# A change to a kernel

A Trainium2 kernel in Tile. Each change is traced through the code before it is run; then its result is given, and at the end why.

## The inputs

From the reference program:

~~~python
D_MODEL = 2048
BATCH = 1
SEQ = 256
DEPTH = 2
DEC_BATCH = 8
DEC_SEQ = 4
PAST_LEN = 2048
PAGE_SIZE = 128
N_MIXERS = 2
N_CONV_LAYERS = (DEPTH + 1) // 2
N_SSM_LAYERS = DEPTH // 2
N_META = 16
D_CONV = D_MODEL
CONV_WIDTH = 3
SSM_GROUP_WIDTH = 16
SSM_GROUPS = D_MODEL // SSM_GROUP_WIDTH
SSM_STATE = 64
D_FF = 4 * D_MODEL
NORM_EPS = 1e-6
kernel_name = "hybrid_shortconv_s5_decoder_step"
~~~

The reference program's inputs, by name, type and shape:

~~~text
x_prompt: float32 [1, 256, 2048]
x_sample: float32 [8, 4, 2048]
state_conv: float32 [1, 8, 2, 2048]
state_ssm_re: float32 [1, 8, 128, 64]
state_ssm_im: float32 [1, 8, 128, 64]
meta_tokens: float32 [16, 2048]
norm_mixer: float32 [2, 2048]
norm_mlp: float32 [2, 2048]
norm_final: float32 [2048]
conv_w_in: float32 [1, 2048, 6144]
conv_w: float32 [1, 3, 2048]
conv_w_out: float32 [1, 2048, 2048]
ssm_lambda_re: float32 [1, 128, 64]
ssm_lambda_im: float32 [1, 128, 64]
ssm_log_step: float32 [1, 128]
ssm_b_re: float32 [1, 128, 64, 16]
ssm_b_im: float32 [1, 128, 64, 16]
ssm_c_re: float32 [1, 128, 16, 64]
ssm_c_im: float32 [1, 128, 16, 64]
ssm_d: float32 [1, 2048]
ssm_glu_w_a: float32 [1, 2048, 2048]
ssm_glu_w_b: float32 [1, 2048, 2048]
mlp_w_up: float32 [2, 2048, 8192]
mlp_w_down: float32 [2, 8192, 2048]
~~~

## The kernel

This version passes the check below. Parts that the changes do not touch are left out, as marked.

~~~python
import math
from contextlib import ExitStack
import concourse.bass as bass
import concourse.tile as tile
from concourse import mybir
from concourse.masks import make_identity
F32 = mybir.dt.float32
F32R = mybir.dt.float32r
I32 = mybir.dt.int32
AF = mybir.ActivationFunctionType
ALU = mybir.AluOpType
PSUM = bass.MemoryType.PSUM
DRAM = bass.MemoryType.DRAM
P = 128
D = 2048
DFF = 8192
NT = D // P
NK = 76
NP = 68
NS = 8
NM = 4
NL = NK - NM
N0 = 4 * NK
N1 = 4 * NL
EPS = 1e-6
LOOK = 2
NRAW = 4
PARTS = (6, 10)
NPHASE1 = 4
class WeightStream:
    def __init__(self, nc, pool, slots):
        self.nc, self.pool, self.slots = nc, pool, slots
        self.raw, self.split = {}, {}
        self.idx = 0
        self.ndma = 0
        self.nprep = 0
    def dma_to(self, n):
        while self.ndma < min(n, len(self.slots)):
            r = self.pool.tile([P, 2, 512], F32, tag="raw", name="raw", bufs=NRAW)
            self.nc.sync.dma_start(out=r, in_=self.slots[self.ndma][0])
            self.raw[self.ndma] = r
            self.ndma += 1
    def prep_to(self, n):
        while self.nprep < min(n, len(self.slots)):
            i = self.nprep
            self.dma_to(i + 1)
            r = self.raw.pop(i)
            hi = self.pool.tile([P, 2, 512], F32R, tag="whi", name="whi", bufs=3)
            lo = self.pool.tile([P, 2, 512], F32R, tag="wlo", name="wlo", bufs=3)
            self.nc.scalar.activation(out=hi, in_=r, func=AF.Copy)
            eng = self.nc.gpsimd if self.slots[i][1] == "pool" else self.nc.vector
            eng.tensor_tensor(out=lo, in0=r, in1=hi.bitcast(F32), op=ALU.subtract)
            self.split[i] = (hi, lo)
            self.nprep += 1
    def take(self):
        i = self.idx
        self.prep_to(i + LOOK + 1)
        self.dma_to(i + LOOK + 1 + NRAW)
        self.idx += 1
        return self.split.pop(i)
def build(ctx, tc, I, O, dbg=None):
    nc = tc.nc
    V, S, G, T = nc.vector, nc.scalar, nc.gpsimd, nc.tensor
    cp = ctx.enter_context(tc.tile_pool(name="cp", bufs=1))
    wp = ctx.enter_context(tc.tile_pool(name="wp", bufs=1))
    rp = ctx.enter_context(tc.tile_pool(name="rp", bufs=1))
    tp = ctx.enter_context(tc.tile_pool(name="tp", bufs=2))
    pp = ctx.enter_context(tc.tile_pool(name="pp", bufs=1, space=PSUM))
    dp = ctx.enter_context(tc.tile_pool(name="dp", bufs=1, space=DRAM))
    ctx.enter_context(tc.manual_schedule())
    def psum():
        return pp.tile([P, 512], F32, tag="ps", name="ps", bufs=7)
    def psum1():
        return pp.tile([P, 512], F32, tag="px", name="px", bufs=1)
    slots = []
    def wslot(w, k0, c0, eng="dve"):
        slots.append((w[k0 * P:(k0 + 2) * P, c0:c0 + 512].rearrange("(t p) c -> p t c", p=P), eng))
    def wgroup(w, kts, c0, eng="dve"):
        for k0 in range(kts[0], kts[-1] + 1, 2):
            wslot(w, k0, c0, eng)
    KALL = list(range(NT))
    K1 = list(range(PARTS[0]))
    K2 = list(range(PARTS[0], NT))
    def wmlp(l):
        up, down = I["mlp_w_up"][l], I["mlp_w_down"][l]
        for f in range(9):
            if f < 8:
                for mg in range(2):
                    wgroup(up, KALL, f * 1024 + mg * 512)
            if f > 0:
                for mg in range(4):
                    wgroup(down, list(range((f - 1) * 8, f * 8)), mg * 512)
# ... lines 93 to 107 left out
    W = WeightStream(nc, wp, slots)
    tasks = []
    bg = []
    heavy = [True]
    def later(fn, delay=1, front=False):
        if front:
            i = 0
            while i < len(tasks) and tasks[i][2]:
                i += 1
            tasks.insert(i, (W.idx + delay, fn, True))
        else:
            tasks.append((W.idx + delay, fn, False))
    pend = []
    def run_pend():
        p = pend[:]
        pend.clear()
        for f in reversed(p):
            f()
    def pop_tasks(n):
        run_pend()
        if tasks and tasks[0][2] and tasks[0][0] <= W.idx:
            tasks.pop(0)[1]()
            if heavy[0]:
                return
        k = 0
        i = 0
        while i < len(tasks) and k < n:
            if not tasks[i][2] and tasks[i][0] <= W.idx:
                tasks.pop(i)[1]()
                k += 1
            else:
                i += 1
    def flush():
        while tasks or pend:
            run_pend()
            if tasks:
                tasks.pop(0)[1]()
    def group(kts, rhs, n, rate=1, fast=False):
        ps = [psum() for _ in range(4)]
        def mm(m, kk, si, hi, lo):
            xh, xl = rhs(kts[si + kk])
            o = ps[m][:, :n]
            wh, wl = hi[:, kk, m * P:(m + 1) * P], lo[:, kk, m * P:(m + 1) * P]
            T.matmul(out=o, lhsT=wh, rhs=xh, start=si == 0 and kk == 0, stop=False)
            T.matmul(out=o, lhsT=wh, rhs=xl, start=False, stop=False)
            T.matmul(out=o, lhsT=wl, rhs=xh, start=False, stop=si + 2 >= len(kts) and kk == 1)
        for si in range(0, len(kts), 2):
            while si == 0 and len(tasks) > 3 and tasks[3][2]:
                tasks.pop(0)[1]()
            hi, lo = W.take()
            if si + 2 >= len(kts):
                order = [(m, kk) for m in range(4) for kk in range(2)]
            else:
                order = [(m, kk) for kk in range(2) for m in range(4 if si else 3)]
                if si == 0:
                    order += [(3, 0), (3, 1)]
            for m, kk in order[:4]:
                mm(m, kk, si, hi, lo)
            pop_tasks(rate)
            for m, kk in order[4:]:
                mm(m, kk, si, hi, lo)
            if len(tasks) > 5 or fast:
                pop_tasks(rate)
            else:
                run_pend()
            if bg:
                f = bg.pop(0)
                if f is not None:
                    f()
        return ps
    ident = cp.tile([P, P], F32, name="ident")
    ones = cp.tile([P, P], F32, name="ones")
    pv = cp.tile([P, P], F32, name="pv")
    a4 = cp.tile([P, 4, 64], F32, name="a4")
    h = cp.tile([P, NT, N0], F32, name="h")
    acc = cp.tile([P, N0], F32, name="acc")
    rstd = cp.tile([P, N0], F32, name="rstd")
    rstd2 = cp.tile([P, N0], F32, name="rstd2")
    one1 = cp.tile([P, 1], F32, name="one1")
    MIX, MLP, FIN, CONV = 0, 32, 64, 80
    def pcol(base, t):
        return pv[:, base + t:base + t + 1]
    V.memset(one1, 1.0)
    V.memset(ones, 1.0)
    make_identity(nc, ident)
    wc = tp.tile([P, 1], F32, tag="warm", name="wc")
    S.activation(out=wc, in_=one1, func=AF.Sqrt)
    xin = rp.tile([P, 2 * 8 * N0], F32, tag="HID", name="xin", bufs=2)
    xin2 = rp.tile([P, 2 * 8 * N0], F32, tag="HID", name="xin2", bufs=2)
    xc = [xin[:, 0:4096].rearrange("p (j c) -> p j c", j=4), xin2[:, 0:4096].rearrange("p (j c) -> p j c", j=4)]
    big = rp.tile([P, 12000], F32, tag="BIG", name="big")
    vyr = rp.tile([P, 2112], F32, tag="VYR", name="vyr")
    past = big[:, 6400:6656].rearrange("p (t r) -> p t r", t=NT)
    ncv = big[:, 6656:6944].rearrange("p (t r) -> p t r", t=NT)
    meta = I["meta_tokens"].rearrange("(k j) d -> k j d", j=4)
    xpr = I["x_prompt"][0].rearrange("(k j) d -> k j d", j=4)
    xsm = I["x_sample"]
    prow = xin[:, 4096:4096 + P]
    prow2 = xin[:, 4096 + P:4096 + 2 * P]
    def load_xp(c, n):
        nc.sync.dma_start(out=xc[c // 1024][NM:NP, :, c % 1024:c % 1024 + n], in_=xpr[:, :, c:c + n])
    load_xp(0, 256)
    nc.sync.dma_start(out=prow[0:32], in_=I["norm_mixer"].rearrange("l (t p) -> (l t) p", p=P))
    W.dma_to(1)
    load_xp(256, 256)
    load_xp(512, 512)
    W.dma_to(2)
    load_xp(1024, 512)
    W.dma_to(3)
    load_xp(1536, 512)
    W.dma_to(NRAW)
    for hf in range(2):
        G.dma_start(out=xc[hf][0:NM], in_=meta[:, :, hf * 1024:hf * 1024 + 1024])
        G.dma_start(out=xc[hf][NP:NK], in_=xsm[:, :, hf * 1024:hf * 1024 + 1024])
    G.dma_start(out=prow2[0:32], in_=I["norm_mlp"].rearrange("l (t p) -> (l t) p", p=P))
    G.dma_start(out=prow2[32:48], in_=I["norm_final"].rearrange("(t p) -> t p", p=P))
    G.dma_start(out=prow2[48:96], in_=I["conv_w"][0].rearrange("w (t p) -> (w t) p", p=P))
    scv = big[:16, 4096:4096 + D]
    for b in range(2):
        G.dma_start(out=scv[b * NS:(b + 1) * NS, :], in_=I["state_conv"][0][:, b, :])
    def cols(ap, n):
        v = ap.rearrange("p (j k) -> p j k", j=4)
        return v[:, :, v.shape[2] - n // 4:]
    def square_acc(t, n, eng=None):
        hv, av = cols(h[:, t, :], n), cols(acc[:, :n], n)
        if t == 0:
            S.activation(out=av, in_=hv, func=AF.Square)
            return
        sq = tp.tile([P, N0], F32, tag="sq", name="sq")
        S.activation(out=cols(sq[:, :n], n), in_=hv, func=AF.Square)
        pend.append(lambda: (eng or V).tensor_tensor(out=acc[:, :n], in0=acc[:, :n], in1=sq[:, :n], op=ALU.add))
    def norm_tile(x, t, n, base, eng=None):
        square_acc(t, n, eng)
        hv = cols(h[:, t, :], n)
        xh, xl = cols(x[:, 0, t, :n], n), cols(x[:, 1, t, :n], n)
        g = pcol(base, t)
        S.activation(out=xh, in_=hv, func=AF.Copy, scale=g)
        pend.append(lambda: V.scalar_tensor_tensor(out=xl, in0=hv, scalar=g, in1=xh.bitcast(F32),
                                                   op0=ALU.mult, op1=ALU.subtract))
    def rsqrt_from(ps, s, y, out, then=None):
        V.tensor_scalar(out=s, in0=ps, scalar1=1.0 / D, scalar2=EPS, op0=ALU.mult, op1=ALU.add)
        S.activation(out=out, in_=s, func=AF.Sqrt)
        def rest():
            V.reciprocal(out=y, in_=out)
            V.tensor_tensor(out=out, in0=y, in1=y, op=ALU.mult)
            V.scalar_tensor_tensor(out=out, in0=out, scalar=-0.5, in1=s, op0=ALU.mult, op1=ALU.mult)
            V.scalar_tensor_tensor(out=out, in0=out, scalar=1.5, in1=y, op0=ALU.add, op1=ALU.mult)
            if then is not None:
                then()
        pend.append(rest)
    def make_rstd(n, then=None):
        ps = psum1()
        T.matmul(out=ps[:, :n], lhsT=ones, rhs=acc[:, :n], start=True, stop=True)
        s = tp.tile([P, N0], F32, tag="sq", name="ns")
        y = tp.tile([P, N0], F32, tag="sq", name="ny")
        rsqrt_from(ps[:, :n], s[:, :n], y[:, :n], rstd[:, :n], then)
    xs = rp.tile([P, 2, NT, N0], F32R, tag="XS", name="xs")
    def params():
        ps = psum1()
        T.transpose(out=ps[:, :32], in_=prow[:32], identity=ident[:32, :32])
        V.tensor_copy(out=pv[:, :32], in_=ps[:, :32])
    def params2():
        ps = psum1()
        T.transpose(out=ps[:, :96], in_=prow2[:96], identity=ident[:96, :96])
        pend.append(lambda: V.tensor_copy(out=pv[:, 32:], in_=ps[:, :96]))
    def load_x(t, ps):
        for j in range(4):
            T.transpose(out=ps[:, j * NK:(j + 1) * NK],
                        in_=xc[t // 8][:NK, j, (t % 8) * P:(t % 8 + 1) * P], identity=ident[:NK, :NK])
        def copy():
            V.tensor_copy(out=h[:, t, :], in_=ps[:, :N0])
            norm_tile(xs, t, N0, MIX, G)
        pend.append(copy)
    for t in range(2):
        load_x(t, psum())
    params()
    run_pend()
    W.prep_to(1)
    for t in range(2, 6):
        load_x(t, psum())
        run_pend()
    W.prep_to(2)
    for t in range(6, 8):
        load_x(t, psum())
        run_pend()
    for t in range(8, NT):
        later(lambda t=t: load_x(t, psum1()), 1)
    later(params2, 7)
    def load_past():
        ps = psum1()
        for t in range(NT):
            T.transpose(out=ps[:, t * 16:(t + 1) * 16], in_=scv[:, t * P:(t + 1) * P], identity=ident[:16, :16])
        pend.append(lambda: V.tensor_copy(out=past, in_=ps[:, :256].rearrange("p (t r) -> p t r", t=NT)))
    def rstd_conv():
        make_rstd(N0, lambda: V.tensor_tensor(out=rstd2, in0=rstd, in1=rstd, op=ALU.mult))
    d_wk = dp.tile([2, 64, P, 64], F32, name="d_wk")
    d_c = dp.tile([2, 64, P, 16], F32, name="d_c")
    d_m1 = dp.tile([NT, 2, 64, 4, 2, 64], F32, name="d_m1")
    d_m2 = dp.tile([NT, 2, 64, 4, 2, 64], F32, name="d_m2")
    d_t = dp.tile([4, 16, P, 4, 16], F32, name="d_t")
    def prep_tasks():
        L = []
        st = {}
        LOG2E = 1.4426950408889634
        LN2H, LN2L = 0.693359375, -2.12194440e-4
        MAGIC = 12582912.0
        TWO_PI_A, TWO_PI_B = 6.28125, 1.9340515136718750e-3
        TWO_PI_C = 2 * math.pi - TWO_PI_A - TWO_PI_B
        EXPC = [1.0 / math.factorial(k) for k in range(9)]
        def nat(i, n=64):
            return st["vy"][:, i * 64:i * 64 + n]
        def t_alloc():
            st["vy"] = rp.tile([P, 2112], F32, tag="VYR", name="nat")
            st["big"] = rp.tile([P, 12000], F32, tag="BIG", name="prep")
            bg_ = st["big"]
            G.dma_start(out=nat(0), in_=I["ssm_lambda_re"][0])
            G.dma_start(out=nat(1), in_=I["ssm_lambda_im"][0])
            G.dma_start(out=nat(2, 1), in_=I["ssm_log_step"].rearrange("o g -> g o"))
            G.dma_start(out=nat(30, 16), in_=I["ssm_d"][0].rearrange("(g c) -> g c", c=16))
            G.dma_start(out=bg_[:, 0:1024], in_=I["ssm_b_re"][0].rearrange("g p c -> g (p c)"))
            G.dma_start(out=bg_[:, 1024:2048], in_=I["ssm_b_im"][0].rearrange("g p c -> g (p c)"))
        L.append(t_alloc)
        L += [None] * 3
        def vexp(x, out, ta, tb, tcc):
            V.tensor_scalar(out=ta, in0=x, scalar1=-87.0, scalar2=88.0, op0=ALU.max, op1=ALU.min)
            V.tensor_scalar(out=tb, in0=ta, scalar1=LOG2E, scalar2=MAGIC, op0=ALU.mult, op1=ALU.add)
            V.tensor_scalar(out=tb, in0=tb, scalar1=-MAGIC, scalar2=None, op0=ALU.add)
            V.scalar_tensor_tensor(out=ta, in0=tb, scalar=-LN2H, in1=ta, op0=ALU.mult, op1=ALU.add)
            V.scalar_tensor_tensor(out=ta, in0=tb, scalar=-LN2L, in1=ta, op0=ALU.mult, op1=ALU.add)
            V.tensor_scalar(out=tcc, in0=ta, scalar1=EXPC[8], scalar2=None, op0=ALU.mult)
            for k in range(7, 0, -1):
                V.scalar_tensor_tensor(out=tcc, in0=tcc, scalar=EXPC[k], in1=ta, op0=ALU.add, op1=ALU.mult)
            V.tensor_scalar(out=tcc, in0=tcc, scalar1=1.0, scalar2=None, op0=ALU.add)
            V.tensor_scalar(out=tb.bitcast(I32), in0=tb, scalar1=127.0, scalar2=8388608.0, op0=ALU.add, op1=ALU.mult)
            V.tensor_tensor(out=out, in0=tcc, in1=tb, op=ALU.mult)
        def t_exp():
            vexp(nat(2, 1), nat(3, 1), nat(4, 1), nat(5, 1), nat(6, 1))
            V.tensor_scalar(out=nat(7), in0=nat(0), scalar1=nat(3, 1), scalar2=None, op0=ALU.mult)
            vexp(nat(7), nat(24), nat(4), nat(5), nat(6))
        def t_trig():
# ... lines 348 to 354 left out
            V.tensor_scalar(out=r, in0=r, scalar1=-3.1415925, scalar2=3.1415925, op0=ALU.max, op1=ALU.min)
            S.activation(out=nat(25), in_=r, func=AF.Sin)
            V.scalar_tensor_tensor(out=n_, in0=r, scalar=-1.0, in1=r, op0=ALU.mult, op1=ALU.max)
            V.tensor_scalar(out=n_, in0=n_, scalar1=-1.0, scalar2=math.pi / 2, op0=ALU.mult, op1=ALU.add)
            S.activation(out=nat(26), in_=n_, func=AF.Sin)
        def cmul(o, a, b):
            t = nat(4)
            G.tensor_tensor(out=nat(o), in0=nat(a), in1=nat(b), op=ALU.mult)
            G.tensor_tensor(out=t, in0=nat(a + 1), in1=nat(b + 1), op=ALU.mult)
            G.tensor_tensor(out=nat(o), in0=nat(o), in1=t, op=ALU.subtract)
            G.tensor_tensor(out=nat(o + 1), in0=nat(a), in1=nat(b + 1), op=ALU.mult)
            G.tensor_tensor(out=t, in0=nat(a + 1), in1=nat(b), op=ALU.mult)
            G.tensor_tensor(out=nat(o + 1), in0=nat(o + 1), in1=t, op=ALU.add)
        def t_abar():
# ... lines 369 to 381 left out
            V.tensor_tensor(out=nat(7), in0=nr, in1=li, op=ALU.mult)
            V.tensor_tensor(out=nat(6), in0=nat(6), in1=nat(7), op=ALU.subtract)
            V.tensor_tensor(out=nat(17), in0=nat(6), in1=nat(27), op=ALU.mult)
        def t_pow():
            cmul(10, 8, 8)
            cmul(12, 10, 8)
            cmul(14, 10, 10)
            for n in range(1, 4):
                cmul(16 + 2 * n, 14 + 2 * n, 8)
        def t_a4():
            ps = psum1()
            for ri in range(2):
                T.transpose(out=ps[:64, ri * P:(ri + 1) * P], in_=nat(14 + ri), identity=ident)
            T.transpose(out=ps[:16, 256:256 + P], in_=nat(30, 16), identity=ident)
            V.tensor_copy(out=nat(28, P)[:16], in_=ps[:16, 256:256 + P])
            for g2 in range(2):
                sl = slice(g2 * 64, g2 * 64 + 64)
                re = ps[:64, 0:P].rearrange("p (q g) -> p q g", g=2)[:, :, g2]
                im = ps[:64, P:2 * P].rearrange("p (q g) -> p q g", g=2)[:, :, g2]
# ... lines 401 to 405 left out
        def t_w(ri, tau):
            bg_ = st["big"]
            b = [bg_[:, x * 1024:(x + 1) * 1024].rearrange("g (p c) -> g p c", c=16) for x in range(2)]
            tmp = bg_[:, 2048:3072].rearrange("g (p c) -> g p c", c=16)
            wb = bg_[:, 3072:7168].rearrange("g (p t c) -> g p t c", t=4, c=16)
            e = [nat(16 + 2 * tau + x).unsqueeze(2).to_broadcast([P, 64, 16]) for x in range(2)]
            o = wb[:, :, tau, :]
            G.tensor_tensor(out=o, in0=b[ri], in1=e[0], op=ALU.mult)
            G.tensor_tensor(out=tmp, in0=b[1 - ri], in1=e[1], op=ALU.mult)
            G.tensor_tensor(out=o, in0=o, in1=tmp, op=ALU.subtract if ri == 0 else ALU.add)
        def t_wm(ri, tau):
            bg_ = st["big"]
            wb = bg_[:, 3072:7168].rearrange("g (p t c) -> g p t c", t=4, c=16)
            mb = bg_[:, 7168:11264].rearrange("g (j c p) -> g j c p", j=4, c=16)
            S.activation(out=mb[:, 3 - tau], in_=wb[:, :, tau, :].rearrange("g p c -> g c p"), func=AF.Copy)
        def t_wout(ri):
            bg_ = st["big"]
            G.dma_start(out=d_wk[ri].rearrange("p g x -> g p x"),
                        in_=bg_[:, 3072:7168].rearrange("g (p x) -> g p x", p=64))
        def t_m1out(ri, a):
            for g in (2 * a, 2 * a + 1):
                G.dma_start(out=d_m1[:, g % 2, :, g // 2, ri, :],
                            in_=st["big"][g::8, 7168:11264].rearrange("t (x p) -> t x p", p=64))
        for ri in range(2):
            for tau in range(4):
                L.append(lambda ri=ri, tau=tau: t_w(ri, tau))
                L += [None, None]
            L += [None]
            for tau in range(4):
                L.append(lambda ri=ri, tau=tau: t_wm(ri, tau))
            L += [None, lambda ri=ri: t_wout(ri)]
            L += [lambda ri=ri, a=a: t_m1out(ri, a) for a in range(4)]
            L += [None] * 6
        def t_cload():
            bg_ = st["big"] = rp.tile([P, 12000], F32, tag="BIG", name="prep2")
            G.dma_start(out=bg_[:, 0:1024], in_=I["ssm_c_re"][0].rearrange("g c p -> g (c p)"))
            G.dma_start(out=bg_[:, 1024:2048], in_=I["ssm_c_im"][0].rearrange("g c p -> g (c p)"))
        def t_cneg():
            bg_ = st["big"]
            G.tensor_scalar(out=bg_[:, 1024:2048], in0=bg_[:, 1024:2048], scalar1=-1.0, scalar2=None, op0=ALU.mult)
        L.extend([t_cload, None, None, None, t_cneg])
        def cbuf(ri, hf):
            off = 4096 + ((ri * 2 + hf) % 2) * 2560
            return st["big"][:, off:off + 2560].rearrange("g (p i c) -> g p i c", p=32, i=5)
        def t_m2(ri, hf, i):
            bg_ = st["big"]
            ps_ = slice(hf * 32, hf * 32 + 32)
            c = [bg_[:, x * 1024:(x + 1) * 1024].rearrange("g (c p) -> g p c", c=16)[:, ps_, :] for x in range(2)]
            o = cbuf(ri, hf)[:, :, i, :]
            if i == 0:
                G.tensor_copy(out=o, in_=c[ri])
                return
            tmp = bg_[:, 2048:2560].rearrange("g (p c) -> g p c", c=16)
            a = [nat(8 + 2 * (i - 1) + x)[:, ps_].unsqueeze(2).to_broadcast([P, 32, 16]) for x in range(2)]
            G.tensor_tensor(out=o, in0=c[ri], in1=a[0], op=ALU.mult)
            G.tensor_tensor(out=tmp, in0=c[1 - ri], in1=a[1], op=ALU.mult)
            G.tensor_tensor(out=o, in0=o, in1=tmp, op=ALU.add if ri == 0 else ALU.subtract)
        def t_m2out(ri, hf, a):
            cb = cbuf(ri, hf)
            ps_ = slice(hf * 32, hf * 32 + 32)
            if a == 0:
                G.dma_start(out=d_c[ri].rearrange("p g x -> g p x")[:, ps_, :], in_=cb[:, :, 0, :])
            for g in (2 * a, 2 * a + 1):
                G.dma_start(out=d_m2[:, g % 2, ps_, g // 2, ri, :],
                            in_=cb[g::8, :, 1:5, :].rearrange("t p i c -> t p (i c)"))
        for ri in range(2):
            for hf in range(2):
                for i in range(5):
                    L.append(lambda ri=ri, hf=hf, i=i: t_m2(ri, hf, i))
                    L.append(None)
                for a in range(4):
                    L.append(lambda ri=ri, hf=hf, a=a: t_m2out(ri, hf, a))
        L += [None] * 4
        def t_kalloc():
            st["big"] = rp.tile([P, 12000], F32, tag="BIG", name="prep3")
            G.memset(st["big"][:, 7168:11264], 0.0)
            G.dma_start(out=d_t.rearrange("j c (a g) i e -> (j c a) (g i e)", a=2), in_=st["big"][:, 7168:11264])
        def kld(c):
            off = (c % 2) * 2560
            b = st["big"]
            return (b[:, off:off + 2048].rearrange("r (g x) -> r g x", g=32),
                    b[:, off + 2048:off + 2560].rearrange("r (g x) -> r g x", g=32))
        def t_kload(c):
            wl, cl = kld(c)
            gs = slice(c * 32, c * 32 + 32)
            G.dma_start(out=wl, in_=d_wk.rearrange("r p g x -> (r p) g x")[:, gs, :])
            G.dma_start(out=cl, in_=d_c.rearrange("r p g x -> (r p) g x")[:, gs, :])
        def ks():
            return st["big"][:64, 5120:7168].rearrange("r (g e) -> r g e", e=16)
        def t_kmm(c, part):
            wl, cl = kld(c)
            if part == 0:
                st["kps"] = psum1()
            ps = st["kps"]
            for g in range(part * 8, part * 8 + 8):
                T.matmul(out=ps[:64, g * 16:(g + 1) * 16], lhsT=wl[:, g, :], rhs=cl[:, g, :], start=True, stop=True)
            if part == 3:
                S.activation(out=ks()[:, c * 32:(c + 1) * 32, :], in_=ps[:64, :512].rearrange("r (g e) -> r g e", e=16),
                             func=AF.Copy)
        def t_d():
            tmp = st["big"][:16, 0:2048].rearrange("r (g e) -> r g e", e=16)
            G.tensor_tensor(out=tmp, in0=ident[:16, :16].unsqueeze(1).to_broadcast([16, P, 16]),
                            in1=nat(28, P)[:16].unsqueeze(2).to_broadcast([16, P, 16]), op=ALU.mult)
            G.tensor_tensor(out=ks()[:16], in0=ks()[:16], in1=tmp, op=ALU.add)
        def t_tout(tau, j):
            G.dma_start(out=d_t[j, :, :, j + tau, :], in_=ks()[tau * 16:(tau + 1) * 16])
        L.append(t_kalloc)
        L += [lambda: t_kload(0), lambda: t_kload(1)]
        L += [None] * 12
        for c in range(4):
            for part in range(4):
                L.append(lambda c=c, part=part: t_kmm(c, part))
            if c < 2:
                L.append(lambda c=c: t_kload(c + 2))
            L += [None] * 8
        L += [t_d, None]
        for tau in range(4):
            for j in range(4 - tau):
                L += [lambda tau=tau, j=j: t_tout(tau, j), None]
        return L
    ct = [big[:, i * 304:(i + 1) * 304] for i in range(4)]
    vx = [big[:, 1216 + i * 456:1216 + (i + 1) * 456].rearrange("p (b k) -> p b k", b=6) for i in range(4)]
    z = [None, None]
    def rhs_of(x):
        return lambda kt: (x[:, 0, kt, :], x[:, 1, kt, :])
    def rhs_hid(b):
        return lambda kt: (b[kt // 8][:, 0, kt % 8, :], b[kt // 8][:, 1, kt % 8, :])
    def split(src, dh, dl):
        S.activation(out=dh, in_=src, func=AF.Copy)
        pend.append(lambda: V.tensor_tensor(out=dl, in0=src, in1=dh.bitcast(F32), op=ALU.subtract))
    def ev_c(i, ps):
        V.tensor_tensor(out=ct[i], in0=ps[:, :N0], in1=rstd2, op=ALU.mult)
    def ev_h(t, i, ps):
        v = vx[i]
        V.tensor_tensor(out=v[:, 2:6, :].rearrange("p b k -> p (b k)"), in0=ps[:, :N0], in1=ct[i], op=ALU.mult)
        G.tensor_copy(out=v[:, 0:2, 1:NP], in_=v[:, 4:6, 0:NP - 1])
        G.memset(v[:, 0:2, 0:1], 0.0)
        G.tensor_copy(out=v[:, 0:2, NP:NK], in_=past[:, t, :].rearrange("p (b s) -> p b s", b=2))
        G.tensor_copy(out=ncv[:, t, :].rearrange("p (b k) -> p b k", b=2), in_=v[:, 4:6, NP - 1:NK])
    def ev_b(t, i, ps):
        v = vx[i].rearrange("p b k -> p (b k)")
        c1 = tp.tile([P, N0], F32, tag="ea", name="c1")
        S.activation(out=c1, in_=v[:, 0:N0], func=AF.Copy, scale=pcol(CONV, t))
        b = tp.tile([P, N0], F32, tag="eb", name="b")
        V.tensor_tensor(out=b, in0=ps[:, :N0], in1=rstd, op=ALU.mult)
        V.scalar_tensor_tensor(out=c1, in0=v[:, NK:NK + N0], scalar=pcol(CONV + 16, t), in1=c1,
                               op0=ALU.mult, op1=ALU.add)
        V.scalar_tensor_tensor(out=c1, in0=v[:, 2 * NK:2 * NK + N0], scalar=pcol(CONV + 32, t), in1=c1,
                               op0=ALU.mult, op1=ALU.add)
        V.tensor_tensor(out=c1, in0=b, in1=c1, op=ALU.mult)
        zt = z[t // 8]
        split(c1, zt[:, 0, t % 8, :], zt[:, 1, t % 8, :])
    for mg in range(4):
        for part in range(3):
            if mg == 0 and part == 0:
                later(rstd_conv, 7)
            ps = group(KALL, rhs_of(xs), N0, fast=mg == 0 and part == 0)
            if mg % 2 == 0 and part == 2:
                z[mg // 2] = rp.tile([P, 2, 8, N0], F32R, tag="HID", name="z", bufs=2)
            for i in range(4):
                t = mg * 4 + i
                if part == 0:
                    later(lambda i=i, p=ps[i]: ev_c(i, p), front=True)
                    if mg == 0 and i == 3:
                        later(load_past)
                elif part == 1:
                    later(lambda t=t, i=i, p=ps[i]: ev_h(t, i, p), front=True)
                else:
                    later(lambda t=t, i=i, p=ps[i]: ev_b(t, i, p), front=True)
    def h_add(t, ps, n):
        hv = cols(h[:, t, :], n)
        V.tensor_tensor(out=hv, in0=hv, in1=cols(ps[:, :n], n), op=ALU.add)
    cvt = [None]
    def conv_state_out(c):
        if c == 0:
            cvt[0] = rp.tile([P, 2112], F32, tag="VYR", name="cvt")
        cv = cvt[0]
        ps = psum1()
        for t in range(4):
            T.transpose(out=ps[:18, t * P:(t + 1) * P], in_=ncv[:, c * 4 + t, :], identity=ident)
        def ev():
            S.activation(out=cv[:18, c * 512:(c + 1) * 512], in_=ps[:18, :512], func=AF.Copy)
            if c == 3:
                for b in range(2):
                    G.dma_start(out=O[2][0, 0, b:b + 1, :], in_=cv[b * 9:b * 9 + 1, :D])
                    G.dma_start(out=O[5][0, :, b, :], in_=cv[b * 9 + 1:b * 9 + 9, :D])
        pend.append(ev)
    xs_mlp = rp.tile([P, 2, NT, N0], F32R, tag="XS", name="xs_m0")
    def ev_out(x, t, ps, n, base):
        h_add(t, ps, n)
        norm_tile(x, t, n, base)
    for mg in range(4):
        ps = group(KALL, rhs_hid(z), N0)
        for i in range(4):
            later(lambda t=mg * 4 + i, p=ps[i]: ev_out(xs_mlp, t, p, N0, MLP), front=True)
        if mg == 0:
            for c in range(4):
                later(lambda c=c: conv_state_out(c))
        if mg == 2:
            bg.extend(prep_tasks())
    if dbg and dbg.get("stage") == 1:
        flush()
        nc.sync.dma_start(out=dbg["h"], in_=h)
        return
    def ev_up(hb, i, ps, n):
        zt = tp.tile([P, N0], F32, tag="ea", name="zt")
        V.tensor_tensor(out=zt[:, :n], in0=ps[:, :n], in1=rstd[:, :n], op=ALU.mult)
        at = tp.tile([P, N0], F32, tag="eb", name="at")
        V.scalar_tensor_tensor(out=at[:, :n], in0=zt[:, :n], scalar=0.0, in1=zt[:, :n], op0=ALU.max, op1=ALU.mult)
        split(at[:, :n], hb[:, 0, i, :n], hb[:, 1, i, :n])
    def mlp(x, n, base, last_ev):
        later(lambda: make_rstd(n), 5)
        hb = [None] * 8
        for f in range(9):
            if f < 8:
                hb[f] = rp.tile([P, 2, 8, N0], F32R, tag="HID", name="hid", bufs=2)
                for mg in range(2):
                    ps = group(KALL, lambda kt: (x()[:, 0, kt, :n], x()[:, 1, kt, :n]), n)
                    for i in range(4):
                        later(lambda b=hb[f], k=mg * 4 + i, p=ps[i]: ev_up(b, k, p, n), front=True)
            if f > 0:
                b = hb[f - 1]
                for mg in range(4):
                    ps = group(range(8), lambda kt: (b[:, 0, kt, :n], b[:, 1, kt, :n]), n)
                    for i in range(4):
                        t = mg * 4 + i
                        later(lambda t=t, p=ps[i]: h_add(t, p, n), front=True)
                    if f == 8:
                        for i in range(4):
# ... lines 635 to 637 left out
    SPLIT = 12
    def ssm_alloc():
        xr = ssm["xr"] = rp.tile([P, 2 * NT * N0], F32, tag="XS", name="ssm_xr")
        ssm["U"] = xr[:, 0:64 * NK].rearrange("p (q k) -> p q k", q=64)
        vy = rp.tile([P, 2112], F32, tag="VYR", name="vy")
        ssm["vy"] = [vy[:NK, i * 512:(i + 1) * 512] for i in range(4)]
        ssm["nvy"] = 0
        b = rp.tile([P, 12000], F32, tag="BIG", name="ssm_big")
# ... lines 646 to 666 left out
        tb = rp.tile([P, 2 * 8 * N0], F32, tag="HID", name="ssm_tb", bufs=2)
# ... lines 668 to 676 left out
    def ssm_h0(ri):
        ps = psum1()
        for a in range(4):
            T.transpose(out=ps[:, a * P:(a + 1) * P], in_=ssm["h0"][:, ri, a, :], identity=ident)
        pv_ = ps[:, :512].rearrange("p (s q) -> p s q", s=NS)
        for pi in range(2):
            q0 = 0 if pi == 0 else PARTS[0] * 4
            V.tensor_copy(out=ssm["SH"][pi][:, NP:NK, ri, :], in_=pv_[:, :, q0:q0 + PARTS[pi] * 4])
    def vy_next():
        v = ssm["vy"][ssm["nvy"] % 4]
        ssm["nvy"] += 1
        return v
    def st_a(t, psum=psum):
        x1 = tp.tile([P, N0], F32, tag="ea", name="x1")
        if t < SPLIT:
            S.activation(out=x1, in_=h[:, t, :], func=AF.Copy, scale=pcol(MIX + 16, t))
        else:
            G.tensor_scalar(out=x1, in0=h[:, t, :], scalar1=pcol(MIX + 16, t), scalar2=None, op0=ALU.mult)
        ps = psum()
        for j in range(4):
            T.transpose(out=ps[:NK, j * P:(j + 1) * P], in_=x1[:, j * NK:(j + 1) * NK], identity=ident)
# ... lines 698 to 701 left out
        if t % 2 and t < SPLIT:
            pend.append(lambda: V.tensor_copy(out=dst, in_=src))
        else:
            pend.append(lambda: S.activation(out=dst, in_=src, func=AF.Copy))
    def st_b(t, psum=psum):
        v = ssm.pop(("v", t))
        ps = psum()
        for q in range(4):
            T.transpose(out=ps[:, q * NK:(q + 1) * NK], in_=v[:, q * P:(q + 1) * P], identity=ident[:NK, :NK])
        dst = ssm["U"][:, t * 4:t * 4 + 4, :]
        src = ps[:, :N0].rearrange("p (q k) -> p q k", q=4)
        if t % 2:
            pend.append(lambda: S.activation(out=dst, in_=src, func=AF.Copy))
        else:
            pend.append(lambda: V.tensor_copy(out=dst, in_=src))
    HALF = (slice(0, 64), slice(64, 128))
    def load_m1(t):
        for g2, g in enumerate(HALF):
            nc.sync.dma_start(out=ssm["m1"][t % 5][g, :, g], in_=d_m1[t, g2].rearrange("x q r p -> x (q r) p"))
    def load_m2(t):
        for g2, g in enumerate(HALF):
            nc.sync.dma_start(out=ssm["m2"][t % 2][g, :, g], in_=d_m2[t, g2].rearrange("x q r p -> x (q r) p"))
    def load_t(t):
        for g2, g in enumerate(HALF):
            nc.sync.dma_start(out=ssm["tt"][t % 6][g, :, g],
                              in_=d_t.rearrange("j c g i e -> (j c) g (i e)")[:, t * 8 + g2:t * 8 + 8:2, :])
    def part_of(t):
        return (0, t) if t < PARTS[0] else (1, t - PARTS[0])
    def st_m1(t):
        m = ssm["m1"][t % 5]
        pi, tl = part_of(t)
        sh = ssm["SH"][pi]
        for qq in range(2):
            ps = psum()
            for n in range(4):
                T.matmul(out=ps[:, n * NK:(n + 1) * NK], lhsT=m[:, qq * 4 + n, :],
                         rhs=ssm["U"][:, t * 4 + qq * 2 + n // 2, :], start=True, stop=True)
            pr = ps[:, :N0].rearrange("p (q r k) -> p q r k", q=2, r=2)
            q0 = tl * 4 + qq * 2
            d1 = sh[:, 1:NP, :, q0:q0 + 2].rearrange("p s r q -> p q r s")
            d2 = sh[:, NK:85, :, q0:q0 + 2].rearrange("p s r q -> p q r s")
            if pi == 0 and qq == 1:
                V.tensor_copy(out=d1, in_=pr[:, :, :, 0:NP - 1])
                V.tensor_copy(out=d2, in_=pr[:, :, :, NP - 1:NK])
            else:
                S.activation(out=d1, in_=pr[:, :, :, 0:NP - 1], func=AF.Copy)
                S.activation(out=d2, in_=pr[:, :, :, NP - 1:NK], func=AF.Copy)
        if t + 5 < NT:
            load_m1(t + 5)
    def powers(n):
        pr, pi_ = ssm["pw"]
        t1 = ssm["st"][0][:, 0:64]
        for o, x, y, op in ((pr, pr, pi_, ALU.subtract), (pi_, pi_, pr, ALU.add)):
            G.tensor_tensor(out=o[:, n, :], in0=x[:, n - 1, :], in1=pr[:, 0, :], op=ALU.mult)
            G.tensor_tensor(out=t1, in0=y[:, n - 1, :], in1=pi_[:, 0, :], op=ALU.mult)
            G.tensor_tensor(out=o[:, n, :], in0=o[:, n, :], in1=t1, op=op)
    def qrange(pi):
        q0 = 0 if pi == 0 else PARTS[0] * 4
        return q0, PARTS[pi] * 4
    NBK, LBK = 4, 17
    def st_scan(pi):
        sh = ssm["SH"][pi]
        q0, nq = qrange(pi)
        bv = sh[:, 0:NP].rearrange("p (b s) r q -> p b s r q", b=NBK)
        cnt = [0]
        def tmp(nb):
            i = cnt[0] % 6
            cnt[0] += 1
            return tmp2[:, i * 320:i * 320 + nb * 2 * nq].rearrange("p (b r q) -> p b r q", b=nb, r=2)
        def coef(k, nb):
            return a4[:, 2 * k:2 * k + 2, q0:q0 + nq].unsqueeze(1).to_broadcast([P, nb, 2, nq])
        def step(items):
            us = []
            for prev, dst, nb in items:
                u, tr = tmp(nb), tmp(nb)
                V.tensor_tensor(out=u, in0=coef(1, nb), in1=prev[:, :, ::-1, :], op=ALU.mult)
                V.tensor_tensor(out=tr, in0=coef(0, nb), in1=prev, op=ALU.mult)
                us.append((u, tr, dst))
            for u, tr, dst in us:
                V.tensor_tensor(out=dst, in0=dst, in1=u, op=ALU.add)
            for u, tr, dst in us:
                V.tensor_tensor(out=dst, in0=dst, in1=tr, op=ALU.add)
# ... lines 784 to 787 left out
        def carry(c, dst):
            t = tmp2[:, 1280:1280 + 4 * nq].rearrange("p (a q) -> p a q", a=4)
            e, f = pr[:, LBK - 1], pi_[:, LBK - 1]
            V.tensor_tensor(out=t[:, 0], in0=f, in1=c[:, 1], op=ALU.mult)
            V.tensor_tensor(out=t[:, 1], in0=f, in1=c[:, 0], op=ALU.mult)
            V.tensor_tensor(out=t[:, 2], in0=e, in1=c[:, 0], op=ALU.mult)
            V.tensor_tensor(out=t[:, 3], in0=e, in1=c[:, 1], op=ALU.mult)
            V.tensor_tensor(out=dst[:, 0], in0=dst[:, 0], in1=t[:, 0], op=ALU.subtract)
            V.tensor_tensor(out=dst[:, 1], in0=dst[:, 1], in1=t[:, 1], op=ALU.add)
            V.tensor_tensor(out=dst, in0=dst, in1=t[:, 2:4], op=ALU.add)
# ... lines 798 to 804 left out
        for b in range(1, NBK):
# ... lines 806 to 812 left out
            V.tensor_tensor(out=hi_, in0=hi_, in1=t3, op=ALU.add)
            V.tensor_tensor(out=hr, in0=hr, in1=t2, op=ALU.subtract)
            V.tensor_tensor(out=hi_, in0=hi_, in1=t1, op=ALU.add)
    def st_scan_samples(pi):
        sh = ssm["SH"][pi]
        q0, nq = qrange(pi)
        x, y = (s_[:, 0:NS * nq].rearrange("p (s q) -> p s q", s=NS) for s_ in ssm["st"])
        dst, src = sh[:, NK + 1:NK + 1 + NS], sh[:, NP:NK]
        ar, ai = (a4[:, k, q0:q0 + nq].unsqueeze(1).to_broadcast([P, NS, nq]) for k in (0, 3))
        for ri in range(2):
            d = dst[:, :, ri]
            G.tensor_tensor(out=x, in0=ar, in1=src[:, :, ri], op=ALU.mult)
            G.tensor_tensor(out=y, in0=ai, in1=src[:, :, 1 - ri], op=ALU.mult)
            G.tensor_tensor(out=x, in0=x, in1=y, op=ALU.subtract if ri == 0 else ALU.add)
            G.tensor_tensor(out=d, in0=d, in1=x, op=ALU.add)
    def st_t(t):
        ps = ssm[("y", t)] = psum()
        for ql in range(4):
            T.matmul(out=ps[:NK, ql * P:(ql + 1) * P], lhsT=ssm["U"][:, t * 4 + ql, :], rhs=ssm["tt"][t % 6][:, ql, :],
                     start=ql == 0, stop=False)
        if t + 6 < NT:
            load_t(t + 6)
    def st_y(t):
        pi, tl = part_of(t)
        ps = ssm.pop(("y", t))
        for n in range(8):
            T.matmul(out=ps[:NK, n // 2 * P:(n // 2 + 1) * P], lhsT=ssm["SH"][pi][:, 0:NK, n % 2, tl * 4 + n // 2],
                     rhs=ssm["m2"][t % 2][:, n, :], start=False, stop=n == 7)
        if t + 2 < NT:
            load_m2(t + 2)
        y = ssm[("yt", t)] = vy_next()
        S.activation(out=y.rearrange("k (i g c) -> k g i c", i=4, g=8),
                     in_=ps[:NK, :512].rearrange("k (g i c) -> k g i c", g=8, i=4), func=AF.Copy)
    def g_at(t):
        p0 = PARTS[0]
        if t < p0:
            return gh[0][:, t, :], gh[0][:, p0 + t, :]
        n = NT - 2 * p0
        hi = gh[1][:, t - p0, :]
        return hi, (gh[0][:, p0 + t, :] if t < p0 + n else gh[1][:, t, :])
    def st_c(t):
        y = ssm.pop(("yt", t)).rearrange("k (i x) -> k i x", i=4)
        ps = psum()
        for i in range(4):
            T.transpose(out=ps[:, i * NK:(i + 1) * NK], in_=y[:, i, :],
                        identity=ident[:NK, :NK])
        gt = tp.tile([P, N0], F32, tag="eb", name="gt")
        S.activation(out=gt[:, :N1].rearrange("p (i k) -> p i k", i=4),
                     in_=ps[:, :N0].rearrange("p (i k) -> p i k", i=4)[:, :, NM:], func=AF.Gelu_apprx_tanh)
        gt_hi, gt_lo = g_at(t)
        S.activation(out=gt_hi, in_=gt[:, :N1], func=AF.Copy)
        G.tensor_tensor(out=gt_lo, in0=gt[:, :N1], in1=gt_hi.bitcast(F32), op=ALU.subtract)
    def warm_sqrt():
        w = tp.tile([P, 1], F32, tag="warm", name="warm")
        S.activation(out=w, in_=one1, func=AF.Sqrt)
    alloc_done = [False]
    def ssm_pre(t):
        def sa():
            if not alloc_done[0]:
                ssm_alloc()
                later(lambda: ssm_h0(0), 3)
                later(lambda: ssm_h0(1), 4)
                for n in range(1, LBK):
                    powers(n)
                alloc_done[0] = True
            square_acc(t, N0)
            if t < SPLIT:
                st_a(t, psum1)
            if t == 11:
                warm_sqrt()
        if t < SPLIT:
            later(sa, 1)
            later(lambda: st_b(t, psum1), 2)
        else:
            later(sa, 1)
    heavy[0] = False
    mlp(lambda: xs_mlp, N0, MLP, ssm_pre)
    assert not bg
    flush()
    if dbg and dbg.get("stage") == 2:
        nc.sync.dma_start(out=dbg["h"], in_=h)
        return
    for t in range(SPLIT, NT):
        st_a(t)
        if t == SPLIT + 1:
            run_pend()
    ps = psum()
    accv = acc.rearrange("p (j k) -> p j k", j=4)
    for j in range(4):
        T.matmul(out=ps[:, :NK], lhsT=ssm["sel"][:, j, :], rhs=accv[:, j, :], start=j == 0, stop=j == 3)
    rT = rstd2[:, :NK]
    rsqrt_from(ps[:, :NK], rstd2[:, NK:2 * NK], rstd2[:, 2 * NK:3 * NK], rT)
    run_pend()
    for t in range(SPLIT, NT):
        st_b(t)
    run_pend()
    tmp2 = ssm["tmp"]
    gh[0] = rp.tile([P, NT, N1], F32R, tag="HID", name="g0", bufs=2)
    def scale_u(t):
        u = ssm["U"][:, t * 4:t * 4 + 4, :]
        V.tensor_tensor(out=u, in0=u, in1=rT.unsqueeze(1).to_broadcast([P, 4, NK]), op=ALU.mult)
# ... lines 914 to 930 left out
    for t in range(5):
        st_t(t)
    def y_run(ts):
        ts = list(ts)
        for n, t in enumerate(ts):
            if ("y", t) not in ssm:
                st_t(t)
            st_y(t)
            if n > 0:
                st_c(ts[n - 1])
        st_c(ts[-1])
    y_run(TP1)
    part = ssm["part"]
    fin = ssm["fin"]
    def fin_copy(pi):
        q0, nq = qrange(pi)
        G.tensor_copy(out=fin[0].rearrange("p (s r q) -> p s r q", s=9, r=2)[:, :, :, q0:q0 + nq],
                      in_=ssm["SH"][pi][:, NK:85])
    fin_copy(0)
    def rhs_g(kt):
        return g_at(kt)
    for gi in range(NPHASE1):
        ps = group(K1, rhs_g, N1, 0)
# ... lines 954 to 956 left out
    gh[1] = rp.tile([P, NT, N1], F32R, tag="HID", name="g1", bufs=2)
    y_run(TP2)
    def fin_tr(a):
        ps = psum1()
        n = 4 if a < 2 else 1
        for s in range(n):
            T.transpose(out=ps[:, s * P:(s + 1) * P], in_=fin[0][:, (a * 4 + s) * P:(a * 4 + s + 1) * P], identity=ident)
        S.activation(out=fin[1][:, a * 512:a * 512 + n * P], in_=ps[:, :n * P], func=AF.Copy)
        if a == 2:
            fv = fin[1].rearrange("r (s x) -> r s x", s=9)
            for ri in range(2):
                rows = slice(ri * 64, ri * 64 + 64)
                G.dma_start(out=O[3 + ri][0, 0].rearrange("(q g) p -> q (g p)", g=2), in_=fv[rows, 0, :])
                G.dma_start(out=O[6 + ri][0].rearrange("s (q g) p -> q s (g p)", g=2), in_=fv[rows, 1:9, :])
    fin_copy(1)
    for a in range(3):
        later(lambda a=a: fin_tr(a), 4 + a)
    xs_l1 = [None]
    held = []
    def ev_gb(mg, i, ps, pt):
        sg = ssm["sg"][(mg % 2) * 4 + i]
        src = ps[:, :N1]
        if pt is not None:
            V.tensor_tensor(out=pt, in0=pt, in1=src, op=ALU.add)
            src = pt
        S.activation(out=sg, in_=src, func=AF.Sigmoid)
    def ev_ga(mg, i, ps, pt):
        t = mg * 4 + i
        sg = ssm["sg"][(mg % 2) * 4 + i]
        src = ps[:, :N1]
        if pt is not None:
            V.tensor_tensor(out=pt, in0=pt, in1=src, op=ALU.add)
            src = pt
        V.tensor_tensor(out=sg, in0=sg, in1=src, op=ALU.mult)
        hv = cols(h[:, t, :], N1)
        V.tensor_tensor(out=hv, in0=hv, in1=cols(sg, N1), op=ALU.add)
        (held if hold[0] else tasks).append((W.idx, lambda: norm_l1(t), False))
    def norm_l1(t):
        if xs_l1[0] is None:
            xs_l1[0] = rp.tile([P, 2, NT, N0], F32R, tag="XS", name="xs_m1")
        norm_tile(xs_l1[0], t, N1, MLP + 16)
# ... lines 998 to 1002 left out
        ps = group(K2 if gi < NPHASE1 else KALL, rhs_g, N1)
# ... lines 1004 to 1010 left out
    def fin_ev(t):
        def fe():
            if "xf" not in fb:
                fb["xf"] = rp.tile([P, 2 * NT * N0], F32, tag="XS", name="xf")
                fb["out"] = rp.tile([P, 12000], F32, tag="BIG", name="yout")
            square_acc(t, N1)
            S.activation(out=cols(fb["xf"][:, t * N1:(t + 1) * N1], N1), in_=cols(h[:, t, :], N1), func=AF.Copy,
                         scale=pcol(FIN, t))
        later(fe)
# ... lines 1020 to 1026 left out
        T.matmul(out=psr[:NL, j:j + 1], lhsT=accv[:, j, :], rhs=one1, start=True, stop=True)
# ... lines 1028 to 1043 left out
        cs = slice(mg * 512, mg * 512 + 512)
        nc.sync.dma_start(out=yp[:, :, cs], in_=ov[0:64, :, cs])
        S.dma_start(out=O[1][:, :, cs], in_=ov[64:72, :, cs])
_INS = ["x_prompt", "x_sample", "state_conv", "state_ssm_re", "state_ssm_im", "meta_tokens",
# ... lines 1048 to 1050 left out
_OUTS = [(1, 256, D), (8, 4, D), (1, 1, 2, D), (1, 1, 128, 64), (1, 1, 128, 64),
         (1, 8, 2, D), (1, 8, 128, 64), (1, 8, 128, 64)]
def kernel(**inputs):
# ... lines 1054 to 1058 left out
    for n in _INS:
        a = np.ascontiguousarray(inputs[n])
        arrays[f"in_{n}"] = a
        ins[n] = nc.dram_tensor(f"in_{n}", a.shape, mybir.dt.from_np(a.dtype), kind="ExternalInput").ap()
    for i, s in enumerate(_OUTS):
        outs.append(nc.dram_tensor(f"out_{i}", s, F32, kind="ExternalOutput").ap())
# ... lines 1065 to 1069 left out
~~~

## The check

Each version is built for the chip and then run in the instruction-level simulator with its race detector on. The run must end, and the outputs must be finite and agree with the reference within bounds. A version can fail by a data race, a semaphore race, a deadlock, NaN or inf, wrong values, a read of memory that it has not written, or a refusal by the build. The simulator fills memory that was never written with NaN and refuses most reads of bytes that still belong to an earlier tile. Tile gives a tile its slot at its first write; tiles of one tag take their slots in the order in which the code first writes them, while other ready work may be reordered; a deadlock over slots is found when the kernel is built. The race detector takes semaphore waits and drains, with what follows from them, as order. Queue order serves between TensorE's matmuls and transposes, except in the row-tile case below; on another engine it does not order a compute instruction's write after an earlier compute instruction's read, whatever the distance. It also counts as data races, when nothing orders them, two engines on one PSUM bank and 32-partition quadrant, reads included; two matmuls from different row tiles of one tiling mode into one bank and quadrant; and two Pool instructions in which different Q7 cores both read or both write the same 16 partitions, the cores being counted from each operand's start partition. A wait on an engine's compute instruction covers its earlier compute instructions. Most reads of SBUF or PSUM bytes last written under another tensor's name are refused, padding included.

## Change 1, to the kernel above

~~~diff
--- before.py
+++ after.py
@@ -190,6 +190,10 @@
     V.memset(one1, 1.0)
     V.memset(ones, 1.0)
     make_identity(nc, ident)
+    G.memset(acc, 0.0)
+    wps = psum1()
+    for _ in range(4):
+        T.matmul(out=wps[:, :P], lhsT=ones, rhs=ones, start=True, stop=True)
     wc = tp.tile([P, 1], F32, tag="warm", name="wc")
     S.activation(out=wc, in_=one1, func=AF.Sqrt)
     xin = rp.tile([P, 2 * 8 * N0], F32, tag="HID", name="xin", bufs=2)
@@ -207,6 +211,8 @@
     def load_xp(c, n):
         nc.sync.dma_start(out=xc[c // 1024][NM:NP, :, c % 1024:c % 1024 + n], in_=xpr[:, :, c:c + n])
     load_xp(0, 256)
+    S.dma_start(out=xc[0][0:NM, :, 0:256], in_=meta[:, :, 0:256])
+    S.dma_start(out=xc[0][NP:NK, :, 0:256], in_=xsm[:, :, 0:256])
     nc.sync.dma_start(out=prow[0:32], in_=I["norm_mixer"].rearrange("l (t p) -> (l t) p", p=P))
     W.dma_to(1)
     load_xp(256, 256)
@@ -217,8 +223,10 @@
     load_xp(1536, 512)
     W.dma_to(NRAW)
     for hf in range(2):
-        G.dma_start(out=xc[hf][0:NM], in_=meta[:, :, hf * 1024:hf * 1024 + 1024])
-        G.dma_start(out=xc[hf][NP:NK], in_=xsm[:, :, hf * 1024:hf * 1024 + 1024])
+        c0 = 256 if hf == 0 else 0
+        cs = slice(hf * 1024 + c0, hf * 1024 + 1024)
+        G.dma_start(out=xc[hf][0:NM, :, c0:], in_=meta[:, :, cs])
+        G.dma_start(out=xc[hf][NP:NK, :, c0:], in_=xsm[:, :, cs])
     G.dma_start(out=prow2[0:32], in_=I["norm_mlp"].rearrange("l (t p) -> (l t) p", p=P))
     G.dma_start(out=prow2[32:48], in_=I["norm_final"].rearrange("(t p) -> t p", p=P))
     G.dma_start(out=prow2[48:96], in_=I["conv_w"][0].rearrange("w (t p) -> (w t) p", p=P))
@@ -228,22 +236,28 @@
     def cols(ap, n):
         v = ap.rearrange("p (j k) -> p j k", j=4)
         return v[:, :, v.shape[2] - n // 4:]
-    def square_acc(t, n, eng=None):
+    def square_acc(t, n, eng=None, first=None):
         hv, av = cols(h[:, t, :], n), cols(acc[:, :n], n)
-        if t == 0:
+        if t == 0 if first is None else first:
             S.activation(out=av, in_=hv, func=AF.Square)
             return
         sq = tp.tile([P, N0], F32, tag="sq", name="sq")
         S.activation(out=cols(sq[:, :n], n), in_=hv, func=AF.Square)
-        pend.append(lambda: (eng or V).tensor_tensor(out=acc[:, :n], in0=acc[:, :n], in1=sq[:, :n], op=ALU.add))
+        def add():
+            (eng or V).tensor_tensor(out=acc[:, :n], in0=acc[:, :n], in1=sq[:, :n], op=ALU.add)
+        if eng is None:
+            pend.append(add)
+        else:
+            add()
+    def scale_hi(x, t, n, base):
+        S.activation(out=cols(x[:, 0, t, :n], n), in_=cols(h[:, t, :], n), func=AF.Copy, scale=pcol(base, t))
+    def scale_lo(x, t, n, base):
+        V.scalar_tensor_tensor(out=cols(x[:, 1, t, :n], n), in0=cols(h[:, t, :], n), scalar=pcol(base, t),
+                               in1=cols(x[:, 0, t, :n], n).bitcast(F32), op0=ALU.mult, op1=ALU.subtract)
     def norm_tile(x, t, n, base, eng=None):
         square_acc(t, n, eng)
-        hv = cols(h[:, t, :], n)
-        xh, xl = cols(x[:, 0, t, :n], n), cols(x[:, 1, t, :n], n)
-        g = pcol(base, t)
-        S.activation(out=xh, in_=hv, func=AF.Copy, scale=g)
-        pend.append(lambda: V.scalar_tensor_tensor(out=xl, in0=hv, scalar=g, in1=xh.bitcast(F32),
-                                                   op0=ALU.mult, op1=ALU.subtract))
+        scale_hi(x, t, n, base)
+        pend.append(lambda: scale_lo(x, t, n, base))
     def rsqrt_from(ps, s, y, out, then=None):
         V.tensor_scalar(out=s, in0=ps, scalar1=1.0 / D, scalar2=EPS, op0=ALU.mult, op1=ALU.add)
         S.activation(out=out, in_=s, func=AF.Sqrt)
@@ -274,25 +288,38 @@
         for j in range(4):
             T.transpose(out=ps[:, j * NK:(j + 1) * NK],
                         in_=xc[t // 8][:NK, j, (t % 8) * P:(t % 8 + 1) * P], identity=ident[:NK, :NK])
-        def copy():
-            V.tensor_copy(out=h[:, t, :], in_=ps[:, :N0])
-            norm_tile(xs, t, N0, MIX, G)
-        pend.append(copy)
-    for t in range(2):
-        load_x(t, psum())
+        return ps
+    def load_cp(t, ps):
+        V.tensor_copy(out=h[:, t, :], in_=ps[:, :N0])
+        scale_hi(xs, t, N0, MIX)
+    def load_tile(t):
+        ps = load_x(t, psum1())
+        def cp():
+            load_cp(t, ps)
+            square_acc(t, N0, G, False)
+            pend.append(lambda: scale_lo(xs, t, N0, MIX))
+        pend.append(cp)
+    p8 = [load_x(0, psum())]
     params()
-    run_pend()
-    W.prep_to(1)
-    for t in range(2, 6):
-        load_x(t, psum())
-        run_pend()
+    load_cp(0, p8[0])
+    for t in range(1, 4):
+        p8.append(load_x(t, psum()))
+        load_cp(t, p8[t])
+        if t == 1:
+            W.prep_to(1)
+        scale_lo(xs, t - 1, N0, MIX)
+    scale_lo(xs, 3, N0, MIX)
     W.prep_to(2)
-    for t in range(6, 8):
-        load_x(t, psum())
-        run_pend()
+    for t in range(4, 8):
+        p8.append(load_x(t, psum()))
+    load_cp(4, p8[4])
+    def lo_of(*ts):
+        pend.append(lambda: [scale_lo(xs, t, N0, MIX) for t in ts])
+    later(lambda: (load_cp(5, p8[5]), lo_of(4, 5)))
+    later(lambda: (load_cp(6, p8[6]), load_cp(7, p8[7]), lo_of(6, 7)))
     for t in range(8, NT):
-        later(lambda t=t: load_x(t, psum1()), 1)
-    later(params2, 7)
+        later(lambda t=t: (load_tile(t), square_acc(t - 8, N0, G, False)))
+    later(params2)
     def load_past():
         ps = psum1()
         for t in range(NT):
~~~

### Trace

1. Hunks in order.
 - Setup: `G.memset(acc, 0.0)`, then four `ones` x `ones` matmuls into `wps = psum1()` (tag `px`, one bank).
 - Loads: two `S.dma_start` into columns 0:256 of `xc[0]`, partitions 0:4 and 68:76. The G loads of half 0 shrink to columns 256:1024.
 - `square_acc` gains `first` and adds at once when `eng` is given. `norm_tile` is cut into `scale_hi` and `scale_lo`.
 - Prologue: eight `ps` tiles in `p8`. The copies of 5, 6 and 7 move to tasks, tiles 8 to 15 go through `load_tile`, and `params2` takes delay 1.

2. Memset and warm matmuls. `acc` comes from `cp.tile` above this point, and `V.memset(ones, 1.0)` stands before the matmuls. Pool writes SBUF, which is legal. Each matmul has 128 rows, 128 columns and fp32 output, 512 bytes in one bank, with `start=True`. Nobody reads `wps`.
 Does its unread bank harm the next `px` tile? `params` transposes `prow[:32]` into `ps[:, :32]` on all 128 partitions and reads exactly those columns under its own name. The two writers are both TensorE. The PSUM page of the Trainium skill says matmuls complete in program order. The first uses the whole array and the second a 32-row operand at row 0, so they are not two different row tiles of one mode. No ordering gap appears.

3. Input DMAs. `meta[:, :, 0:256]` is 4 x 4 x 256, and the target `xc[0][0:NM, :, 0:256]` is the same. `xsm[:, :, 0:256]` is 8 x 4 x 256, and NP:NK is 68:76, eight partitions. G at hf=0 has c0=256 and cs=256:1024, so 768 columns on both sides. G at hf=1 has c0=0 and cs=1024:2048, so 1024 columns.
 Is any byte of rows 0:76 missed? Rows 4:68 come from `load_xp` (256+256+512, 512+512). Rows 0:4 and 68:76 come from S plus G. Union complete, and the pieces are disjoint. ScalarE may issue plain DMAs, and Tile places the waits before the transposes.

4. `square_acc`. With `first=None` the test `t == 0 if first is None else first` keeps the old behaviour, so later norms overwrite `acc` at t=0. The load path passes False and relies on the memset.
 `norm_tile` without `eng` still pends the add and then the low half, reversed at the run as before. `scale_lo` reads h, pv and x[:, 0], all written earlier in program order. Its arguments are function parameters, so no loop variable drifts.

5. Prologue, `ps` with 7 slots. p8[0] takes slot 0, `params` fills pv[:, :32] on V, then `load_cp(0)` copies and scales with `pcol(0,0)`. t=1,2,3 take slots 1,2,3 and are copied at once. Low halves: t=1 emits lo 0, t=2 emits lo 1, t=3 emits lo 2, then lo 3 follows. t=4,5,6 take slots 4,5,6.
 Tile 7 is the eighth: which slot? Slot 0, because `load_cp(0)` was emitted earlier. `load_cp(4)` then frees slot 4.
 Live tiles entering the first group are 5, 6 and 7.

6. First group. It asks for four tiles: 3 live + 4 = 7, the exact pool. Do they wait on something behind them? They use slots 1,2,3,4, whose readers are `load_cp(1..4)`, all emitted before the group. Even rotation gives those slots. The fourth (m=3) is written at the end of si=0, after the pop that copies tile 5. No cycle over slots.

7. Task timing; W.idx is 0 when they are queued, so delay 1 is due at the first take. `fast` is true, so there are two pops per pair.
 - si=0: pop 1 runs `load_cp(5)` and pends lo 4,5. Pop 2 emits lo 4,5, then `load_cp(6)`, `load_cp(7)`, and pends lo 6,7.
 - si=2: pop 1 emits lo 6,7, then `load_tile(8)` and the square of 0. Pop 2 runs cp 8 with the square of 8, then starts tile 9 and the square of 1.
 - si=4: pop 1 emits lo 8 and cp 9, and starts tile 10.
 - si=8 starts 14 and 15.
 - si=10, pop 1: cp 15 and the square of 15, then `params2`. Pop 2: lo 15 and the copy of `params2`.
 Needs: si=0 reads xs 0,1; si=2 reads 2,3; si=4 reads 4,5; si=6 reads 6,7; si=8 reads 8,9; si=14 reads 14,15. Each is emitted beforehand. At the tightest late place, xs 10 needs cp in si=4 and lo in si=6 before si=10. No unwritten `xs` is read.

8. Single `px` slot. Each `load_tile` writes a tile whose reader `cp` sits in `pend`, and every pop calls `run_pend()` before the next task writes. Tile 9 therefore comes after the copy of tile 8, and `params2` after cp 15. `rstd_conv` is due at idx 7, si=12, after the `params2` copy at si=10 pop 2. The chain advances.

9. Is `acc` complete at `rstd_conv`? Squares 0 to 7 come with tasks 8 to 15, and squares 8 to 15 with their `cp`. The last is 15, at si=10 pop 1. All 16 adds are emitted immediately because `eng` is G, and `make_rstd` comes at si=12. Each tile is counted once, over the full 304 columns.
 `h` is unchanged until `h_add`, much later.
 Could the Pool adds cross cores? Every operand starts at partition 0, so each core keeps its own 16 partitions, and Tile orders the chain on `acc`.

10. The `sq` tag has two buffers. Each square is written by S and consumed by an add emitted immediately, so none is stranded. `ns` and `ny` in `make_rstd` meet no square before `rest` runs at the following pop.

11. `params2` and lifetimes. `prow2` is loaded by three G DMAs into rows 0:96, and all 96 are transposed; pv columns 32: get 96 columns. `xin` and `xin2` are last read at si=10 or earlier, while `z` on tag HID is first written in part 2 of mg=0. The next group's tiles find the slots of 5, 6 and 7 free, and its `while` loop pops `ev_c(0)` before its first matmul, freeing one more. Parts of `mlp` and `ssm_alloc` are left out, but the changed helpers keep their signatures there.

12. Weighing. No fault came out. The riskiest new access is the first write of the first group's `ps` tiles with p8[5..7] still held, seven of seven slots. `load_cp(4, p8[4])`, emitted before the group, closes it. Second is the early `acc` read, closed by the delay of 7 on `rstd_conv`. The forecast is that the version passes.

Verdict before the run: it passes the check (chance of passing: 87 in 100).

### Result

The version passed the check.

## Why change 1 passed

A near version deadlocked:

~~~text
DeadlockException: Deadlock detected!
Tile sq_471 (needed by I-472, InstActivation from kernel.py::245) is waiting for a slot of tag 'sq' (without tag= or offset=, a tile's tag is its name) of pool 'tp' (bufs=2); all of that tag's slots are held by sq_465, sq_469.
Tile raw_497 (needed by I-498, InstDMACopy from kernel.py::40) is waiting for a slot of tag 'raw' (without tag= or offset=, a tile's tag is its name) of pool 'wp' (bufs=4); all of that tag's slots are held by raw_293, raw_345, raw_397, raw_449.
If the tiles on a line above must be live at the same time, raise bufs= for their tag or give some of them another tag.
[cut]
~~~

From that version to this one:

~~~diff
--- before.py
+++ after.py
@@ -244,5 +244,10 @@
         sq = tp.tile([P, N0], F32, tag="sq", name="sq")
         S.activation(out=cols(sq[:, :n], n), in_=hv, func=AF.Square)
-        pend.append(lambda: (eng or V).tensor_tensor(out=acc[:, :n], in0=acc[:, :n], in1=sq[:, :n], op=ALU.add))
+        def add():
+            (eng or V).tensor_tensor(out=acc[:, :n], in0=acc[:, :n], in1=sq[:, :n], op=ALU.add)
+        if eng is None:
+            pend.append(add)
+        else:
+            add()
     def scale_hi(x, t, n, base):
         S.activation(out=cols(x[:, 0, t, :n], n), in_=cols(h[:, t, :], n), func=AF.Copy, scale=pcol(base, t))
@@ -314,7 +319,5 @@
     later(lambda: (load_cp(6, p8[6]), load_cp(7, p8[7]), lo_of(6, 7)))
     for t in range(8, NT):
-        later(lambda t=t: load_tile(t))
-    for t in range(0, 8, 2):
-        later(lambda t=t: (square_acc(t, N0, G, False), square_acc(t + 1, N0, G, False)))
+        later(lambda t=t: (load_tile(t), square_acc(t - 8, N0, G, False)))
     later(params2)
     def load_past():
~~~

The place that could most easily have broken is tag `sq`, which has two buffers. In the load path `S.activation(out=cols(sq[:, :n], n), in_=hv, func=AF.Square)` fills a slot, and only the add into `acc` frees it.

In the near version that add went to `pend`. `run_pend` works on a copy of the list, so when `cp` calls `square_acc` during it, the new add stays pending. The task after it could then call `square_acc` twice. That makes three squares written before any of their adds. The message fits: `sq_471` waits while `sq_465` and `sq_469` hold the slots. Likely these are one square from `cp` and two from a pair task, since the message names no tile t. The `raw_497` wait is likely downstream.

Now `if eng is None` sends the G adds straight to `add()`, so each load-path square's reader is emitted before the next square is written. The second hunk also leaves one extra square per task. By the code, one from `cp` plus one from the task is two, which fits even with pended adds, so for the `sq` slots either hunk alone would likely suffice; neither alone was run.

The rule comes from the message: a tile waits when all slots of its tag are held. The code supplies the count.

On a chip. No chip run of this version is shown, and a pass in the simulator leaves that open.

The trace in hindsight. The forecast was right. Step 10 decided it, with the immediate adds seen in step 9.
- Step 10, "Each square is written by S and consumed by an add emitted immediately", is false beyond the load path: with `eng` None the add is still pended, as step 4 had said.
- Step 7, "At the tightest late place, xs 10", is false: xs 11 gets its low half at the second pop of si=6, xs 10 at the first, and both are read at si=10.
- Step 11, "first written in part 2 of mg=0", is false: `ev_b` is queued after that group and writes `z` during the next one.

Step 12 ranked the `ps` slots first, where the near run names `sq`. The pass settles the slot doubts of steps 6, 8 and 10 for the build.

To carry over. When accumulations into one buffer are moved into deferred tasks, count the scratch tiles written before their deferred readers are emitted, including any written inside the pending-list run just before the task, and compare the count with the tag's `bufs`.
